# A change to a kernel

A Trainium2 kernel in raw Bass. Each change is traced through the code before it is run; then its result is given, and at the end why.

## The inputs

From the reference program:

~~~python
D_MODEL = 1024
BATCH = 1
SEQ = 512
DEPTH = 2
SWA_Q_HEADS = 8
SWA_KV_HEADS = 2
SWA_HEAD_DIM = 64
WINDOW = 128
ROT_DIM = SWA_HEAD_DIM // 4
ROPE_THETA = 500000.0
GDN_HEADS = 4
GDN_HEAD_DIM = 128
CONV_K = 4
GDN_CHUNK = 64
RET_HEADS = 4
RET_QK_DIM = 256
RET_V_DIM = 512
RET_CHUNK = 128
XPOS_THETA = 10000.0
N_GROUPS = 4
EXPERTS_PER_GROUP = 8
N_EXPERTS = N_GROUPS * EXPERTS_PER_GROUP
TOP_K = 2
D_EXPERT = 512
MOE_BLOCK = 128
EPS = 1e-6
SWA_Q_W = SWA_Q_HEADS * SWA_HEAD_DIM
SWA_KV_W = SWA_KV_HEADS * SWA_HEAD_DIM
GDN_W = GDN_HEADS * GDN_HEAD_DIM
EVEN_SPLITS = (SWA_Q_W, SWA_KV_W, SWA_KV_W, 3 * GDN_W, GDN_W, GDN_HEADS, GDN_HEADS)
EVEN_IN = SWA_Q_W + 2 * SWA_KV_W + 4 * GDN_W + 2 * GDN_HEADS
EVEN_MIX = SWA_Q_W + GDN_W
RET_QK_W = RET_HEADS * RET_QK_DIM
RET_V_W = RET_HEADS * RET_V_DIM
ODD_SPLITS = (RET_QK_W, RET_QK_W, RET_V_W, RET_V_W)
ODD_IN = 2 * RET_QK_W + 2 * RET_V_W
ODD_MIX = RET_V_W
kernel_name = 'hybrid_swa_gdn_retention_hmoe'
def setup_inputs(seed: int = 0) -> dict:
    key = jax.random.key(seed)
    ks = jax.random.split(key, 24)
    f32 = jnp.float32
    n_even = (DEPTH + 1) // 2
    n_odd = DEPTH // 2
    def normal(k, shape, scale):
        return jax.random.normal(k, shape, f32) * scale
    def gain(k, shape):
        return 1.0 + 0.02 * jax.random.normal(k, shape, f32)
    dt = jnp.exp(jax.random.uniform(ks[5], (n_even, GDN_HEADS), f32, np.log(1e-3), np.log(1e-1)))
    return {
        'x': normal(ks[0], (BATCH, SEQ, D_MODEL), 1.0),
        'ln_mix_even': gain(ks[1], (n_even, D_MODEL)),
        'w_in_even': normal(ks[2], (n_even, D_MODEL, EVEN_IN), D_MODEL ** -0.5),
        'conv_w_even': normal(ks[3], (n_even, CONV_K, 3 * GDN_W), CONV_K ** -0.5),
        'a_log_even': jnp.log(jax.random.uniform(ks[4], (n_even, GDN_HEADS), f32, 1.0, 16.0)),
        'dt_bias_even': dt + jnp.log(-jnp.expm1(-dt)),
        'q_gain_even': gain(ks[6], (n_even, SWA_HEAD_DIM)),
        'k_gain_even': gain(ks[7], (n_even, SWA_HEAD_DIM)),
        'sinks_even': normal(ks[8], (n_even, SWA_Q_HEADS), 1.0),
        'gdn_gain_even': gain(ks[9], (n_even, GDN_HEAD_DIM)),
        'w_out_even': normal(ks[10], (n_even, EVEN_MIX, D_MODEL), EVEN_MIX ** -0.5),
        'ln_mix_odd': gain(ks[11], (n_odd, D_MODEL)),
        'w_in_odd': normal(ks[12], (n_odd, D_MODEL, ODD_IN), D_MODEL ** -0.5),
        'w_out_odd': normal(ks[13], (n_odd, ODD_MIX, D_MODEL), ODD_MIX ** -0.5),
        'ln_ffn': gain(ks[14], (DEPTH, D_MODEL)),
        'w_router_group': normal(ks[15], (DEPTH, D_MODEL, N_GROUPS), D_MODEL ** -0.5),
        'b_router_group': normal(ks[16], (DEPTH, N_GROUPS), 0.01),
        'w_router_expert': normal(ks[17], (DEPTH, D_MODEL, N_EXPERTS), D_MODEL ** -0.5),
        'b_router_expert': normal(ks[18], (DEPTH, N_EXPERTS), 0.01),
        'w_gate': normal(ks[19], (DEPTH, N_EXPERTS, D_MODEL, D_EXPERT), D_MODEL ** -0.5),
        'w_up': normal(ks[20], (DEPTH, N_EXPERTS, D_MODEL, D_EXPERT), D_MODEL ** -0.5),
        'w_down': normal(ks[21], (DEPTH, N_EXPERTS, D_EXPERT, D_MODEL), D_EXPERT ** -0.5),
    }
def setup_inputs(seed=0):
    import zlib
    import numpy as np
    out = dict(_drawn_inputs(seed))
    spreads = {}
    factors = {'k_gain_even': 2.751}
    for name, (base, spread) in spreads.items():
        noise = np.random.default_rng([zlib.crc32(name.encode()), seed]).standard_normal(out[name].shape)
        drawn = base * np.exp(spread * noise) if base else spread * noise
        out[name] = jnp.asarray(drawn.astype(out[name].dtype))
    for name, factor in factors.items():
        out[name] = (out[name] * factor).astype(out[name].dtype)
    return out
~~~

## The kernel

This version passes the check below. Parts that the changes do not touch are left out, as marked.

~~~python
from contextlib import ExitStack
import numpy as np
import concourse.bass as bass
from concourse import mybir
F32 = mybir.dt.float32
F32R = mybir.dt.float32r
I32 = mybir.dt.int32
ALU = mybir.AluOpType
ACT = mybir.ActivationFunctionType
AX = mybir.AxisListType.X
P = 128
D = 1024
SEQ = 512
NT = SEQ // P
# ... lines 15 to 21 left out
GH, GD, CONV, CH = 4, 128, 4, 128
LEVELS = 7
HB = CH // 2
# ... lines 25 to 41 left out
    for lv in range(LEVELS - 1):
# ... lines 43 to 71 left out
def program(nc, x, ln_mix_even, w_in_even, conv_w_even, a_log_even, dt_bias_even, q_gain_even, k_gain_even,
# ... lines 73 to 80 left out
    with ctx:
# ... lines 82 to 96 left out
        HT, HT_r = sb_twin("HT", [P, KT, SEQ])
# ... lines 98 to 106 left out
        SCR_N, MIXER_N = 14648, 12600
        CO_AT = SCR_N - n_odd
        SCR, SCR_r = sb_twin("SCR", [P, SCR_N])
        QL, QL_r = sb_twin("QL", [P, SLOT // 4])
        PARAMS = 16 * 7
        PB = [ctx.enter_context(nc.psum_tensor(f"bank{i}", [P, 512], F32)) for i in range(8)]
# ... lines 113 to 120 left out
        def split_mm(pe, out, lhs, rhs, first, last):
            for i, (a, b) in enumerate(((0, 0), (0, 1), (1, 0))):
                mm = pe.matmul(out, lhs[a], rhs[b], start=(first and i == 0), stop=(last and i == 2))
            return mm
# ... lines 125 to 177 left out
                chunks += [[]] * (RING - RAW)
            odd_at[name] = (j, len(chunks))
            chunks.append(odd_w[name])
        c_moe.append(len(chunks))
        chunks += [[]] * (6 * (NE // 2))
        E_SLOTS = RING + 1
# ... lines 184 to 190 stand in the diff
        def weight_pieces(s):
            return SPARE_AT if s == SPARE else [(slice(0, SLOT), ring[:, s, :])]
        def weight_row(s, width, k):
            cols, a = next((cols, a) for cols, a in weight_pieces(s) if cols.start <= k * width < cols.stop)
            return a[:, k * width - cols.start:(k + 1) * width - cols.start]
# ... lines 196 to 214 left out
        S = {}
        def sg(name):
            if name not in S:
                S[name] = sem(name)
            return S[name]
        class Steps:
# ... lines 221 to 226 left out
            def wait(self, n=None):
                self.eng.wait_ge(self.sem, self.n if n is None else n)
            def then(self, ins):
                self(ins)
                self.wait()
# ... lines 232 to 244 left out
        def square_act(act, ph, t):
            x_wait(act, ph, t)
            act.activation(XN[:, t, :], X[:, t, :], ACT.Square, accum_out=sumsq[:, t:t + 1]).then_inc(ss_done, 1)
# ... lines 248 to 251 left out
        def norm_act_out(act, ph, q, ks=range(KT)):
# ... lines 253 to 256 left out
            for k in ks:
                at, bank, gain = norm_at(ph, q, k)
                act.wait_ge(tr_done, 8 * ph + 4 * q + k // 2 + 1)
                act.activation((HTU if ph else HTU0)[at], bank, ACT.Copy, scale=gain).then_inc(tr_out_a, 1)
        def norm_pool(pool, ph, step, tiles=range(NT)):
# ... lines 262 to 272 left out
        def norm_dve_out(dve, ph, q, ks):
            for k in ks:
# ... lines 275 to 278 left out
                dve.scalar_tensor_tensor(HT_r[at], bank, gain, (HTU if ph else HTU0)[at].bitcast(F32), ALU.mult, ALU.subtract).then_inc(tr_out_d, 1)
# ... lines 280 to 330 left out
        def split_kvq_act(act, i):
            c, up, a = kvq_part(i)
            act.wait_ge(w_landed[c], landed(c))
            act.copy(up[:, a], slot_of(c)[:, a]).then_inc(sg("e_upper"), 1)
        def split_kvq_dve(dve, i):
            c, up, a = kvq_part(i)
            dve.wait_ge(sg("e_upper"), i + 1)
            dve.tensor_tensor(ring_r[:, c, a], slot_of(c)[:, a], up[:, a].bitcast(F32), ALU.subtract).then_inc(sg("kvq_lower"), 1)
        def gdn_part(a, n):
            return a.rearrange("p (k s n) -> p k s n", k=KT, s=4)[:, :, n % 4, :]
        def split_gdn_act(act, n):
# ... lines 342 to 350 left out
            act.copy(gdn_part(WU0, n), gdn_part(slot_of(c), n)).then_inc(sg("e_upper"), 1)
        def split_gdn_lower(eng, n):
# ... lines 353 to 356 left out
            eng.tensor_tensor(gdn_part(ring_r[:, c % RING, :], n), gdn_part(slot_of(c), n), gdn_part(WU0, n).bitcast(F32), ALU.subtract).then_inc(sg("e_lower"), 1)
        def oute_part(i):
            return c_oute + i // 4, slice(i % 4 * SLOT // 4, (i % 4 + 1) * SLOT // 4)
        def split_oute_act(act, i):
            c, a = oute_part(i)
            act.wait_ge(sg("d_z"), GH)
            act.wait_ge(w_landed[c % RING], landed(c) - (2 if c == c_oute else 1) * 16 * (3 - i % 4))
            act.copy(ring_r[:, 4 + i // 4, a], slot_of(c)[:, a]).then_inc(sg("e_upper"), 1)
# ... lines 365 to 445 left out
        def attn_act(act, step):
            for n in range(8):
# ... lines 448 to 456 left out
                if n == 3:
# ... lines 458 to 463 left out
                    act.activation(beta.rearrange("p (t h) -> p t h", t=NT), A1[:, :, 772:776], ACT.Exp, scale=-1.0).then_inc(sg("g_by_act"), 1)
# ... lines 465 to 469 left out
            act.copy(kT, PB[6][:, :]).then_inc(sg("a_qt_out"), 1)
            for t in range(NT):
                act.wait_ge(sg("a_qt"), t + 2)
                act.copy(qT[:, :, t * P:(t + 1) * P], qt_bank(t)[:, :].rearrange("p (j q) -> p j q", j=4)).then_inc(sg("a_qt_out"), 1)
# ... lines 474 to 476 left out
            for t in range(NT):
                act.wait_ge(sg("a_max"), t + 1)
                w = slice(0, 256) if t else slice(P, 256)
                for h in range(AH):
                    act.activation(SC[:, h, w], SC[:, h, w], ACT.Exp, bias=a_nmax[:, h:h + 1], accum_out=a_sum[:, h:h + 1]).then_inc(sg("a_exp"), 1)
# ... lines 482 to 490 left out
                for hp in range(4):
                    act.wait_ge(sg("a_pt"), 4 * t + hp + 1)
                    o = PT[:, 2 * hp:2 * hp + 2, w]
                    act.copy(o, PB[4 + hp % 2][:, :].rearrange("p (h n) -> p h n", h=2)[:, :, w]).then_inc(sg("a_pt_out"), 1)
# ... lines 495 to 511 left out
        def attn_dve(dve, step):
# ... lines 513 to 537 left out
            for t in range(NT):
# ... lines 539 to 550 left out
                step.wait()
# ... lines 552 to 556 left out
            step.wait()
            dve.tensor_tensor(GL_col, GL_col, G_col, ALU.subtract).then_inc(sg("g_by_dve"), 1)
# ... lines 559 to 562 left out
            for t in range(NT):
# ... lines 564 to 573 left out
                step.wait()
# ... lines 575 to 592 left out
        t4 = lambda a: a.rearrange("p (t n) -> p t n", t=NT)
# ... lines 594 to 617 left out
        def gproj_act(act, n):
# ... lines 619 to 621 left out
            if s < 3:
# ... lines 623 to 627 left out
                act.copy(xc[:, s, 3:515], g_bank(n)[:, :]).then_inc(sg("d_x"), 1)
            else:
                act.wait_ge(sg("d_z"), h + 1)
                act.activation(zs_at(h), t4(g_bank(n)[:, :]), ACT.Silu).then_inc(sg("d_zs"), 1)
# ... lines 632 to 658 left out
        heads = []
        BLOCKS = dict(TTm="scr", qd="scr", kd="scr", kbg="scr", vb="scr", e_dec="ht", nwT="ht", og="ht", n1="ht", e_decT="ring", eGB="ring")
        for u in range(GH):
# ... lines 662 to 665 left out
            w.update(Tc=half(w["nwT"], 0), TTc=half(w["nwT"], 1), Ec=half(w["og"], 0), Cc=half(w["og"], 1),
                     N1c=t4(n1[:, 0:256]), VN=n1[:, 256:384], St=n1[:, 384:512], o_ss=small(4), o_rs=small(4), A=PB[2 * u], B=PB[2 * u + 1])
# ... lines 668 to 671 left out
        vb_scale, brr, kb_scale, o_scale = g_raw, g_abs, g_e, g_sp
# ... lines 673 to 686 left out
        def kk_bank(h):
            return heads[h].B if h in FIRST else heads[h].A
        def ss_at(h):
            return (PB[7], 8 * h) if h in FIRST else (heads[h - 2].B, 0)
        FIRST, SECOND = (0, 1), (2, 3)
        def nth(h, n=0, of=1):
            return 2 * of * (h // 2) + 2 * n + h % 2 + 1
        def set_free(eng):
            eng.wait_ge(sg("a_y"), NT)
            eng.wait_ge(sg("d_z"), GH)
        def nth_tt(h, lv, of_T=False):
            return (4 * (LEVELS - 2) + 2) * (h // 2) + 4 * (lv - 1) + 2 * of_T + h % 2 + 1
        def at_T(h, r):
            return r if h % 2 == 0 else HALVES[1 - HALVES.index(r)]
# ... lines 701 to 712 stand in the diff
            for j in range(4):
                mm = pe.transpose(yt_bank(t)[:, j * P:(j + 1) * P], XN[:, t, 512 + j:1024:4], ident)
            mm.then_inc(sg("m_tr"), 1)
        def out_product(pe, n, g, j, first, last):
            t, half = n // 2, n % 2
# ... lines 718 to 736 stand in the diff
                pe.wait_ge(sg("a_masked"), 4 * NT)
            if h == 2:
                pe.wait_ge(sg("a_pt_out"), 4 * NT)
                pe.wait_ge(sg("a_y"), NT)
            for t in range(NT):
                mm = pe.matmul(heads[h].A[:, t * P:(t + 1) * P], g_val[:, 4 * t + h:4 * t + h + 1].to_broadcast([P, P]), const("cum"), start=True, stop=True)
            mm.then_inc(sg("d_gb"), 1)
        def norms_pe(pe, h):
# ... lines 745 to 747 left out
            if h >= 2:
                pe.wait_ge(sg("d_T"), nth(h - 2, 0, LEVELS))
            H, (bank, at) = heads[h], ss_at(h)
# ... lines 751 to 766 left out
        def kq_pe(pe, h):
            if h == 0:
                g_left_bank(pe, 15)
            if h == 1:
                pe.wait_ge(sg("d_ss_out"), 2)
# ... lines 772 to 777 left out
        def kv_pe(pe, h):
# ... lines 779 to 781 left out
            if h == 1:
                pe.wait_ge(sg("d_kq_out"), 2)
# ... lines 784 to 789 left out
            mm.then_inc(sg("d_kv"), 1)
        def gdn_early_pe(pe):
            for h in FIRST:
                norms_pe(pe, h)
            for h in FIRST:
# ... lines 795 to 800 stand in the diff
                pe.wait_ge(sg("d_T"), nth(h, 0, LEVELS))
                pe.wait_ge(*pair_stage("growth", h))
                for t in range(NT):
                    for r in HALVES:
                        mm = pe.matmul(sq(H.A, r, t), H.Cc[r, t, :], const("diag")[r, :], start=True, stop=True)
                mm.then_inc(sg("d_n1"), 1)
            def level_in(hs, lv):
# ... lines 808 to 811 left out
                pe.wait_ge(sg("d_T"), nth(hs[1], lv, LEVELS))
                for t in range(NT):
                    last = {}
# ... lines 815 to 820 left out
                for h in hs:
                    last[h].then_inc(sg("d_n1"), 1)
            def level_out(hs, lv):
                if lv == 0:
                    return
                pe.wait_ge(sg("d_n1_out"), nth(hs[1], lv - 1, LEVELS - 1))
                pe.wait_ge(sg("d_Tm"), nth(hs[1], lv - 1, LEVELS - 1))
                for t in range(NT):
                    last = {}
                    for h in hs:
                        H = heads[h]
                        for r in HALVES[0:1 if lv == LEVELS - 1 else 2]:
                            a = at_T(h, r)
                            last[h] = pe.matmul(sq(H.A, r, t, 1), H.Tc[a, t, :], H.N1c[a, t, :], start=True, stop=True)
                for h in hs:
                    last[h].then_inc(sg("d_tt"), 1)
# ... lines 837 to 852 stand in the diff
                if n == 0:
                    pe.wait_ge(sg("d_w_out"), h + 1)
                    pe.wait_ge(sg("d_qd"), h + 1)
                    pe.matmul(H.A[:, 0:GD], H.TTm[:, n, :], H.vb[:, n, :], start=True, stop=True).then_inc(sg("d_v"), 1)
                    return
# ... lines 858 to 873 stand in the diff
                for t in range(NT):
                    mm = pe.transpose(heads[h].A[:, t * P:(t + 1) * P], zs_at(h)[:, t, :], ident)
                mm.then_inc(sg("d_zt"), 1)
            def each(f, hs, *a):
                for h in hs:
                    f(h, *a)
            for lv in range(LEVELS):
                level_in(FIRST, lv)
                if lv == 0:
                    for f in (gates_pe, kq_pe, norms_pe):
                        for h in FIRST if f is kq_pe else SECOND:
# ... lines 885 to 887 left out
                if lv in (5, 6):
                    (kk_pe, kq_pe)[lv - 5](pe, SECOND[0])
                level_out(FIRST, lv)
                if lv == 2:
                    kv_pe(pe, 1)
                if lv in (5, 6):
                    (kk_pe, kq_pe)[lv - 5](pe, SECOND[1])
            each(inverse_out, FIRST)
            for lv in range(LEVELS):
                n = lv - 1
# ... lines 898 to 922 stand in the diff
            act.wait_ge(sg("d_silu"), 3 * h + 3)
            if h == 2:
                set_free(act)
            step.then(act.activation(heads[h].sq_q, t4(CV[h][:, 0, :]), ACT.Square))
            act.activation(heads[h].sq_k, t4(CV[h][:, 1, :]), ACT.Square).then_inc(sg("d_sq"), 1)
        def decay_act(act, h):
            act.wait_ge(*pair_stage("diff", h))
            e = heads[h].e_dec
            act.activation(e, e, ACT.Exp).then_inc(sg("d_exp"), 1)
        def growth_act(act, h):
            act.wait_ge(*pair_stage("diff", h))
            act.activation(heads[h].eGB, t4(heads[h].A[:, :]), ACT.Exp).then_inc(sg("d_exp"), 1)
        def decayT_act(act, h):
            act.wait_ge(*pair_stage("max", h))
            e = heads[h].e_decT
            act.activation(e, e, ACT.Exp, scale=-1.0).then_inc(sg("d_exp"), 1)
# ... lines 939 to 943 left out
        def gdn_act(act, step):
            def scaled(h):
# ... lines 946 to 952 left out
                for t in range(NT):
# ... lines 954 to 956 left out
                    if t < NT - 1:
                        step(act.activation(H.kd[:, t, :], kT[:, t * P:(t + 1) * P], ACT.Copy, scale=kd_scale[:, c]))
                    if t == NT - 1:
                        step.wait()
                    last = act.activation(H.vb[:, t, :], vT[:, t * P:(t + 1) * P], ACT.Copy, scale=vb_scale[:, b])
                    if t < NT - 1:
                        step(last)
                last.then_inc(sg("d_scaled"), 1)
            def level(h, lv):
                if lv == 0:
                    return
                H = heads[h]
                r = at_T(h, lo) if lv == LEVELS - 1 else slice(None)
                act.wait_ge(sg("d_n1"), nth(h | 1, lv, LEVELS))
                act.copy(H.N1c[r], t4(H.A[r, 0:NT * HB])).then_inc(sg("d_n1_out"), 1)
# ... lines 972 to 995 stand in the diff
            for lv in range(LEVELS):
                each(level, FIRST, lv)
                if lv == 0:
                    for h in SECOND:
                        squares_act(act, h, step)
                    for h in FIRST:
                        decayT_act(act, h)
                    for f in (decay_act, growth_act, decayT_act):
                        for h in SECOND:
# ... lines 1005 to 1007 left out
            each(inverse_out, FIRST)
            for lv in range(LEVELS):
                n = lv - 1
                each(level, SECOND, lv)
                if 0 <= n < NT:
# ... lines 1013 to 1035 stand in the diff
                    pool.wait_ge(sg("d_rs"), 2)
                    set_free(pool)
                    for H in heads:
                        step(pool.memset(H.TTm[hi, :, lo], 0.0))
                    step.wait()
                    pool.wait_ge(sg("d_eg"), 2)
                pool.wait_ge(sg("d_ss_out"), 2 * g + 2)
                for s in (1, 0):
# ... lines 1044 to 1054 left out
                    else:
                        pool.tensor_scalar(scale_cols(o_scale, g), a, GD ** -0.5, None, ALU.mult).then_inc(sg("d_rs"), 1)
            for h, H in enumerate(heads):
                pool.wait_ge(sg("d_oss"), h + 1)
                step.then(pool.tensor_scalar(H.o_rs, H.o_ss, 1.0 / GD, EPS, ALU.mult, ALU.add))
                pool.tensor_tensor(H.o_rs, H.o_rs, mhalf[:, 0:4], ALU.pow).then_inc(sg("d_ors"), 1)
        def gates_dve_(dve, h, step):
            H = heads[h]
            if h == 0:
                dve.wait_ge(sg("d_z"), GH)
# ... lines 1065 to 1067 left out
            dve.tensor_scalar(H.e_dec, H.e_decT, 0.0, None, ALU.min).then_inc(sg("d_gaps"), 1)
        def norms_out_dve(dve, h):
            dve.wait_ge(sg("d_ss"), 2 if h in FIRST else h + 1)
            bank, at = ss_at(h)
            dve.tensor_copy(n_ss[:, 8 * h:8 * h + 8], bank[:, at:at + 8]).then_inc(sg("d_ss_out"), 1)
# ... lines 1073 to 1083 left out
        def products_dve(dve, h, step):
            H = heads[h]
            table = lambda name: const(name)[:, None, :].to_broadcast([P, NT, HB])
            step.wait()
# ... lines 1088 to 1092 left out
            step.wait()
            dve.tensor_tensor(H.Cc, H.Ec, table("level0"), ALU.mult).then_inc(sg("d_T"), 1)
            dve.wait_ge(sg("d_T"), nth(h, 0, LEVELS))
            if h % 2 == 0:
                dve.tensor_tensor(H.Tc, table("diag"), H.Cc, ALU.subtract).then_inc(sg("d_Tm"), 1)
                return
            step(dve.tensor_tensor(H.Tc[hi], table("diag")[lo], H.Cc[lo], ALU.subtract))
            step.wait()
            dve.tensor_tensor(H.Tc[lo], table("diag")[hi], H.Cc[hi], ALU.subtract).then_inc(sg("d_Tm"), 1)
# ... lines 1102 to 1111 left out
        def gdn_dve(dve, step):
            bc = lambda name, n=P: const(name)[:, None, :].to_broadcast([P, NT, n])
            sq4 = lambda bank, n=0: t4(bank[:, n * NT * HB:(n + 1) * NT * HB])
            def part(a, lv, side):
                return a.rearrange("p t n -> p (t n)").rearrange("p (b s m) -> p b s m", s=2, m=1 << lv)[:, :, side, :]
            def split_oute(i):
                c, a = oute_part(i)
                dve.wait_ge(sg("e_upper"), E_OUT + i + 1)
                dve.tensor_tensor(ring_r[:, c % RING, a], slot_of(c)[:, a], ring_r[:, 4 + i // 4, a].bitcast(F32), ALU.subtract).then_inc(sg("e_lower"), 1)
# ... lines 1121 to 1123 left out
            def later(h):
                H = heads[h]
                dve.wait_ge(*pair_stage("diff", h))
                dve.tensor_tensor(H.e_decT, H.e_decT, bc("later"), ALU.max).then_inc(sg("d_gaps"), 1)
            def scores(h):
# ... lines 1129 to 1131 left out
                dve.tensor_tensor(H.e_decT, H.e_decT, t4(kq_bank(h)[:, :]), ALU.mult).then_inc(sg("d_kq_out"), 1)
            def rest(h):
                H = heads[h]
                dve.wait_ge(*pair_stage("growth", h))
                dve.tensor_tensor(H.qd[:, 1:, :], t4(CV[h][:, 0, :])[:, 1:, :], H.eGB[:, 1:, :], ALU.mult).then_inc(sg("d_qd"), 1)
            def level_mask(h, lv):
                H = heads[h]
                dve.wait_ge(sg("d_n1"), nth(h | 1 if lv else h, lv, LEVELS))
                if lv == 0:
                    dve.wait_ge(sg("d_Tm"), nth(h, 0, LEVELS - 1))
                if lv < LEVELS - 2:
                    step(dve.tensor_tensor(H.Cc, H.Ec, bc(f"level{lv + 1}", HB), ALU.mult))
            def level_out(h, lv):
                H = heads[h]
                if lv:
                    dve.wait_ge(sg("d_tt"), nth_tt(h | 1, lv))
                    dve.wait_ge(sg("d_T"), nth(h, lv, LEVELS))
                step.wait()
                b = sq4(H.A, min(lv, 1))
                if lv == LEVELS - 1:
                    dve.tensor_scalar(H.TTm[lo, :, hi], b[lo], -1.0, None, ALU.mult).then_inc(sg("d_inv"), 1)
                elif lv == LEVELS - 2:
                    step.then(dve.tensor_tensor(H.TTm[lo, :, lo], H.TTc[lo], b[lo], ALU.subtract))
                    dve.tensor_tensor(H.TTm[hi, :, hi], H.TTc[hi], b[hi], ALU.subtract).then_inc(sg("d_T"), 1)
                elif lv == 0:
                    dve.tensor_tensor(H.TTc, bc("diag", HB), b, ALU.subtract).then_inc(sg("d_T"), 1)
                else:
                    new = part(H.TTc, lv, 1)
                    dve.tensor_tensor(new, new, part(b, lv, 1), ALU.subtract).then_inc(sg("d_T"), 1)
# ... lines 1161 to 1170 stand in the diff
                    dve.wait_ge(sg("d_kv_new"), nth(h, n, NT - 1))
                    if n == 0:
                        dve.tensor_copy(H.St, H.A[:, GD:2 * GD]).then_inc(sg("d_S"), 1)
                        return
                    dve.wait_ge(sg("d_S"), nth(h, n - 1, NT - 1))
                    dve.scalar_tensor_tensor(H.St, H.St, H.eGB[:, n, P - 1:P], H.A[:, GD:2 * GD], ALU.mult, ALU.add).then_inc(sg("d_S"), 1)
            def gated(h):
                H = heads[h]
                dve.wait_ge(sg("d_ors"), h + 1)
                for t in range(NT):
                    step(dve.scalar_tensor_tensor(H.og[:, t, :], H.og[:, t, :], H.o_rs[:, t:t + 1], gdn_gain, ALU.mult, ALU.mult))
                step.wait()
                dve.wait_ge(sg("d_zt"), h + 1)
                dve.tensor_tensor(zs_at(h), H.og, t4(H.A[:, :]), ALU.mult).then_inc(sg("d_y"), 1)
            def each(f, hs, *a):
                for h in hs:
                    f(h, *a)
            set_free(dve)
            for lv in range(LEVELS):
# ... lines 1190 to 1204 left out
                if lv == 3:
                    dve.wait_ge(sg("d_scales"), 2)
                    for h in SECOND:
                        row_scale_dve(dve, h, step)
                if lv == 4:
                    dve.wait_ge(sg("d_rs"), 3)
                    each(rest, SECOND)
                if lv in (5, 6):
                    products_dve(dve, lv - 3, step)
            for lv in range(LEVELS):
                n = lv - 1
                each(level_mask, SECOND, lv)
                each(level_out, SECOND, lv)
                each(level_T, SECOND, lv)
                if lv == 0:
# ... lines 1220 to 1237 stand in the diff
        raw_at = (mixed + 8192, 0)
        def raw(l, t):
            a = raw_at[l] + t % 2 * 1024
            return SCR[:, a:a + 1024].rearrange("p (k n) -> p k n", k=KT)
        def oute_pe(pe):
            pe.wait_ge(sg("d_y"), GH)
# ... lines 1244 to 1251 stand in the diff
                if n >= 6:
                    pe.wait_ge(resid, n - 1)
                router_pe(pe, 0, n)
                for g in (1,) if n in EARLY else (0, 1):
                    for j in range(4):
                        mm = out_product(pe, n, g, j, g + j == 0, g == 1 and j == 3)
                mm.then_inc(sg("m_out"), 1)
# ... lines 1259 to 1261 left out
        def oute_act(act):
            for t in range(NT):
                out_upper(act, 1, t)
        def oute_dve(dve, step):
# ... lines 1266 to 1268 left out
            for n in range(8):
                t, half = n // 2, n % 2
                dve.wait_ge(sg("m_out"), n + 1)
                xs = X[:, t, half * 512:(half + 1) * 512]
                dve.tensor_tensor(xs, xs, out_bank(n)[:, :], ALU.add).then_inc(resid, 1)
# ... lines 1274 to 1278 left out
        PAIRS = NE // 2
# ... lines 1280 to 1322 left out
        def moe_wait(l, name, value):
            if by := route_of(name):
                return sg(by), l * len(ROUTE[by]) + ROUTE[by].index(name) + value
            return moe_sem(l, name), value + l * PER_LAYER.get(name, 0)
# ... lines 1327 to 1388 left out
        def router_act(act, l):
            ph = 2 * l + 1
            act.wait_ge(*((sg("r_tr"), NT * RH) if l else (sg("m_tr"), NT)))
            def upper(t):
                act.wait_ge(rstd_done, NT * ph + t + 1)
                act.activation(by_ktile(XNU[:, t, :]), by_column(X[:, t, :]), ACT.Copy, scale=rstd[:, t:t + 1]).then_inc(moe_sem(l, "xn_upper"), 1)
            for t in range(NT):
# ... lines 1396 to 1398 left out
                raw_out(act, act.copy, l, t, 0).then_inc(tr_out_a, 1)
# ... lines 1400 to 1407 left out
        def lower_dve(dve, l, t):
            dve.wait_ge(*moe_wait(l, "xn_upper", t + 1))
            dve.scalar_tensor_tensor(by_ktile(XN_r[:, t, :]), by_column(X[:, t, :]), rstd[:, t:t + 1], by_ktile(XNU[:, t, :].bitcast(F32)),
                                     ALU.mult, ALU.subtract).then_inc(moe_sem(l, "xn_lower"), 1)
# ... lines 1412 to 1453 left out
        def sums_act(act, l):
            act.copy(before_r, const("before"))
            act.copy(ones_r, ones).then_inc(moe_sem(l, "rexp"), 1)
# ... lines 1457 to 1472 left out
        def first_choice(dve, l, step, ts):
            first_of = const("first")[:, None, :].to_broadcast([P, 2 * NG, EPG])
            lg, le, gap_of, oh1 = LG[:, ts, 0:NG], by_group(LG[:, ts, NG:NR]), POSM[:, ts, :], M1[:, ts, :]
            step.wait()
            group = step(dve.tensor_reduce(gmax[:, ts], lg, AX, ALU.max))
            expert = step(dve.tensor_reduce(m1g[:, ts, :], le, AX, ALU.max))
            step.wait(group)
# ... lines 1480 to 1484 left out
            step.wait(expert)
            expert = step(dve.tensor_tensor(by_group(gap_of), le, of_group(m1g[:, ts, :]), ALU.subtract))
            if ts is HEAD_T:
                step.wait(group)
# ... lines 1489 to 1596 left out
        def gather_one(pe, bank, part, t, k, j, stop=False):
# ... lines 1598 to 1683 left out
        def experts_pe(pe, l):
            ms = lambda n: moe_sem(l, n)
            mw = lambda n, v: moe_wait(l, n, v)
            last = PAIRS - 1
# ... lines 1688 to 1695 left out
            def up(i, n):
# ... lines 1697 to 1783 left out
            with pe.If(n_most > SLOTS):
                with pe.Fori(1, SEQ // SLOTS) as b:
                    with pe.Fori(0, PAIRS) as i:
                        n = (b - 1) * PAIRS + i
                        def wait(name):
                            pe.wait_ge(*over_wait(l, name, n))
                            alone(pe)
# ... lines 1791 to 1814 left out
        def experts_act(act, l, step):
            ms = lambda n: moe_sem(l, n)
            mw = lambda n, v: moe_wait(l, n, v)
            last = PAIRS - 1
# ... lines 1819 to 1862 left out
        def experts_dve(dve, l, step):
            ms = lambda n: moe_sem(l, n)
            mw = lambda n, v: moe_wait(l, n, v)
            last = PAIRS - 1
# ... lines 1867 to 2033 left out
        QR, KR = (two(s_(1024)) for _ in range(2))
        QL_, KL_ = (two(SCR_r[:, a:a + 1024]) for a in (0, 1024))
# ... lines 2036 to 2047 left out
        QU_, KU_ = (two(SCR_r[:, s_.n - a:s_.n - a + 1024]) for a in (2048, 1024))
# ... lines 2049 to 2241 left out
        def ret_act(act, step):
# ... lines 2243 to 2245 left out
            def z_out(h, t):
                act.wait_ge(sg("r_z"), NT * h + t + 1)
                act.activation(ZS[:, t, :], PB[4 + t % 2][:, :], ACT.Silu, scale=rstd[:, t:t + 1]).then_inc(sg("r_zs"), 1)
            def yt_out(h, t):
                act.wait_ge(sg("r_tr"), NT * h + t + 1)
                act.copy(YTr[:, t], PB[6 + t % 2][:, :].rearrange("p (j q) -> p j q", j=4)).then_inc(sg("r_yt"), 1)
            for h in range(RH):
                split_act(act, at("z", h))
                for t in range(NT):
                    act.wait_ge(sg("r_v"), NT * h + t + 1)
                    act.activation(VO[:, t, :], PB[4 + t % 2][:, :], ACT.Copy, scale=rstd[:, t:t + 1]).then_inc(sg("r_v_out"), 1)
                    if t in (1, 2):
# ... lines 2258 to 2260 left out
                        act.copy(*((QU_, QR) if t == 1 else (KU_, KR))).then_inc(sg("r_ah"), 1)
                for kt in range(NT):
                    act.wait_ge(sg("r_at"), NT * h + kt + 1)
                    act.copy(AUs[kt], ATr[kt]).then_inc(sg("r_ah"), 1)
                z_out(h, 0)
                split_act(act, at("qk", h + 1) if h < RH - 1 else at("out", h))
                for t in range(NT):
                    act.wait_ge(sg("r_o"), NT * h + t + 1)
                    step.then(act.activation(OY[:, t, :], PB[t][:, :], ACT.Square, accum_out=r_ss[:, t:t + 1]))
                    act.copy(OY[:, t, :], PB[t][:, :]).then_inc(sg("r_o_out"), 1)
# ... lines 2271 to 2291 left out
        def ret_dve(dve, step):
            dve.wait_ge(tables_in, 32)
            cs, sn = const_odd_("xcos"), const_odd_("xsin")
            def rotate(h, which, rtmp=rtmp):
                for s, R in which:
# ... lines 2297 to 2302 left out
                    step.wait()
                    step(dve.tensor_tensor(R[:, 0, :], rtmp[0], rtmp[1], ALU.subtract))
                    dve.tensor_tensor(R[:, 1, :], rtmp[2], rtmp[3], ALU.add).then_inc(sg("r_rot"), 1)
                    step.wait()
                    dve.wait_ge(sg("r_rot"), 2 * h + s + 1)
            def yt_lower(h, t):
                dve.wait_ge(sg("r_yt"), NT * h + t + 1)
                dve.tensor_tensor(YTl[:, t], PB[6 + t % 2][:, :].rearrange("p (j q) -> p j q", j=4), YTr[:, t].bitcast(F32), ALU.subtract).then_inc(sg("r_ytl"), 1)
# ... lines 2311 to 2317 left out
            step.wait()
            def v_lower(h, t):
                dve.wait_ge(sg("r_v_out"), NT * h + t + 1)
                dve.scalar_tensor_tensor(VL[:, t, :], PB[4 + t % 2][:, :], rstd[:, t:t + 1], VO[:, t, :].bitcast(F32), ALU.mult, ALU.subtract).then_inc(sg("r_vl"), 1)
# ... lines 2322 to 2326 left out
            for h in range(RH):
                for t in range(NT) if h else range(2, NT):
                    if t >= 2:
                        dve.wait_ge(sg("r_ah"), 6 * h + t - 1)
                        low, whole, up = (QL_, QR, QU_) if t == 2 else (KL_, KR, KU_)
                        dve.tensor_tensor(low, whole, up.bitcast(F32), ALU.subtract).then_inc(sg("r_al"), 1)
# ... lines 2333 to 2336 left out
                for kt in range(NT):
                    dve.wait_ge(sg("r_ah"), 6 * h + kt + 3)
                    dve.tensor_tensor(AL[kt], ATr[kt], AUs[kt].bitcast(F32), ALU.subtract).then_inc(sg("r_al"), 1)
# ... lines 2340 to 2367 left out
        for h in range(GH):
            released[gdn_at[h]] = (sg("d_z"), h + 1)
        for j, name in enumerate(odd_order):
            released[odd_at[name][1]] = left[j]
        for s in range(RING):
            n = max(m for m in range(E_CHUNKS) if home(0, m) == s)
# ... lines 2374 to 2380 stand in the diff
            return [left[odd_at[last][0]]]
        stored = sem("stored")
        R_END = (0, R_EVEN, R_MOE0, R_ODD, R_MOE1)[upto]
        block = ctx.enter_context(nc.Block())
        @block.sync
        def _(sp):
# ... lines 2387 to 2393 left out
            def load(c):
# ... lines 2395 to 2397 left out
                elif c == c_oute + 1:
                    sp.wait_ge(*pair_stage("kq", 3))
                    sp.wait_ge(sg("d_qd"), GH)
# ... lines 2401 to 2561 left out
~~~

## The check

Each version is built for the chip and then run in the instruction-level simulator with its race detector on. The run must end, and the outputs must be finite and agree with the reference within bounds. A version can fail by a data race, a semaphore race, a deadlock, NaN or inf, wrong values, a read of memory that it has not written, or a refusal by the build. The simulator fills memory that was never written with NaN and refuses most reads of bytes that still belong to an earlier tile.

## Change 1, to the kernel above

~~~diff
--- before.py
+++ after.py
@@ -184,7 +184,7 @@
         E_CHUNKS = 6 * (NE // 2)
         SPARE = RING
         HOMES = ((2, 4, 5, 0, 1, 3, SPARE), (3, 4, 5, 1, 0, SPARE, 2))
-        FIRST_LOADS = ((6, 0, 5, 1, 2, 3, 4), (0, 1, 2, 3, 5, 4, 6))
+        FIRST_LOADS = ((0, 5, 6, 1, 2, 3, 4), (0, 1, 2, 3, 5, 4, 6))
         def home(l, n):
             return HOMES[l][n % E_SLOTS]
         SPARE_AT = [(slice(0, 2048), SCR[:, MIXER_N:SCR_N]), (slice(2048, 3072), QL[:, :]), (slice(3072, SLOT), CE[:, ce["chunk"][0]:ce["rsin"][1]])]
@@ -701,12 +701,20 @@
         def sq(bank, r, t, n=0):
             return bank[r, (n * NT + t) * HB:(n * NT + t + 1) * HB]
         YT = [[SCR_r[:, mixed + a:mixed + a + 2048].rearrange("p (j n) -> p j n", j=4) for a in (4096 * g, 4096 * g + 2048)] for g in range(2)]
+        YT_AHEAD = [SCR_r[:, MIXER_N + a:MIXER_N + a + 1024].rearrange("p (t j q) -> p t j q", t=2, j=4) for a in (0, 1024)]
+        AHEAD_T, LATER_T = (0, 2), (1, 3)
+        def yt(g, t):
+            if g == 0 and t in AHEAD_T:
+                return [a[:, AHEAD_T.index(t)] for a in YT_AHEAD]
+            return [a[:, :, t * P:(t + 1) * P] for a in YT[g]]
+        def nth_part(g, t):
+            return 4 * g + ((AHEAD_T + LATER_T).index(t) if g == 0 else t) + 1
         def yt_bank(t):
             return PB[(4, 6)[t % 2]]
         def y_transposed(g, t):
             return (yt_bank(t)[:, :] if g else XN[:, t, 0:512]).rearrange("p (k q) -> p k q", k=4)
         def out_bank(n):
-            return PB[n if n < 4 else (4, 5, 4, 7)[n - 4]]
+            return PB[(0, 1, 2, 3, 4, 7, 4, 5)[n]]
         def out_transposed(pe, t):
             if t >= 2:
                 pe.wait_ge(sg("m_tr_d"), NT + t - 1)
@@ -718,19 +726,19 @@
             w = [ring_r[:, i, :].rearrange("p (k n) -> p k n", k=4) for i in (4 + g, (c_oute + g) % RING)]
             if n == 1 - g:
                 pe.wait_ge(sg("e_lower"), E_OUT - E_KVQ + 4 * g + j + 1)
-            return split_mm(pe, out_bank(n)[:, :], [a[:, j, t * P:(t + 1) * P] for a in YT[g]],
+            return split_mm(pe, out_bank(n)[:, :], [a[:, j, :] for a in yt(g, t)],
                             [a[:, j, half * 512:(half + 1) * 512] for a in w], first, last)
         EARLY = (0, 1, 2, 3, 5, 7)
         def early_out(pe, n, j):
             if j == 0:
-                pe.wait_ge(sg("m_tr_d"), {1: 3, 3: 4}.get(n, n // 2 + 1))
+                pe.wait_ge(sg("m_tr_d"), nth_part(0, n // 2))
             out_product(pe, n, 0, j, j == 0, False)
         def out_upper(act, g, t):
             act.wait_ge(*((sg("m_tr"), t + 1) if g else (sg("a_y"), t + 1)))
-            act.copy(YT[g][0][:, :, t * P:(t + 1) * P], y_transposed(g, t)).then_inc(sg("m_tr_a"), 1)
+            act.copy(yt(g, t)[0], y_transposed(g, t)).then_inc(sg("m_tr_a"), 1)
         def out_lower(dve, g, t):
-            up, low = (a[:, :, t * P:(t + 1) * P] for a in YT[g])
-            dve.wait_ge(sg("m_tr_a"), 4 * g + t + 1)
+            up, low = yt(g, t)
+            dve.wait_ge(sg("m_tr_a"), nth_part(g, t))
             dve.tensor_tensor(low, y_transposed(g, t), up.bitcast(F32), ALU.subtract).then_inc(sg("m_tr_d"), 1)
         def gates_pe(pe, h):
             if h == 0:
@@ -795,6 +803,14 @@
                 gates_pe(pe, h)
             for h in FIRST:
                 kk_pe(pe, h)
+        def o_of(h):
+            return (PB[3][:, 0:GD], PB[3][:, GD:2 * GD], PB[5][:, 0:GD], PB[3][:, 0:GD])[h]
+        def o_pair(h):
+            return 1 if h in FIRST else h
+        def w_bank(h):
+            return PB[(1, 3, 5, 3)[h]]
+        def T_of(h):
+            return heads[h].B[:, 0:NT * HB] if h in FIRST else PB[5][:, (h - 2) * NT * HB:(h - 1) * NT * HB]
         def gdn_pe(pe):
             def first_level(h):
                 H = heads[h]
@@ -837,16 +853,16 @@
                 for h in hs if lv < LEVELS - 1 else ():
                     H = heads[h]
                     if lv == 1:
-                        pe.wait_ge(*((sg("d_ss_out"), h + 3) if h in FIRST else (sg("d_kq_out"), h + 1)))
+                        pe.wait_ge(*((sg("d_ss_out"), h + 3) if h in FIRST else (sg("d_kq_out"), 3)))
                     for t in range(NT):
                         for r in HALVES:
-                            mm = pe.matmul(sq(H.B, r, t), H.N1c[r, t, :], H.Tc[r, t, :], start=True, stop=True)
+                            mm = pe.matmul(sq(T_of(h), r, t), H.N1c[r, t, :], H.Tc[r, t, :], start=True, stop=True)
                     mm.then_inc(sg("d_tt"), 1)
             def inverse_out(h):
                 H = heads[h]
                 pe.wait_ge(sg("d_inv"), h + 1)
                 for t in range(1, NT):
-                    mm = pe.matmul(H.B[:, t * P:(t + 1) * P], H.kbg[:, t, :], H.TTm[:, t, :], start=True, stop=True)
+                    mm = pe.matmul(w_bank(h)[:, t * P:(t + 1) * P], H.kbg[:, t, :], H.TTm[:, t, :], start=True, stop=True)
                 mm.then_inc(sg("d_w"), 1)
             def step_in(h, n):
                 H = heads[h]
@@ -858,16 +874,21 @@
                 pe.wait_ge(sg("d_S"), nth(h, n - 1, NT - 1))
                 pe.matmul(H.A[:, 0:GD], H.TTm[:, n, :], H.vb[:, n, :], start=True, stop=False)
                 pe.matmul(H.A[:, 0:GD], H.nwT[:, n, :], H.St, start=False, stop=True).then_inc(sg("d_v"), 1)
-                pe.wait_ge(sg("d_o_out"), nth(h, n - 1, NT))
-                pe.matmul(H.B[:, 0:GD], H.qd[:, n, :], H.St, start=True, stop=False)
+                if h in SECOND:
+                    queries_in(h, n)
+            def queries_in(h, n):
+                pe.wait_ge(sg("d_o_out"), nth(o_pair(h), n - 1, NT))
+                pe.matmul(o_of(h), heads[h].qd[:, n, :], heads[h].St, start=True, stop=False)
             def step_out(h, n):
                 H = heads[h]
                 pe.wait_ge(sg("d_v_out"), nth(h, n, NT))
                 if n == 0:
                     pe.wait_ge(sg("d_kq_out"), h + 1)
+                if n and h in FIRST:
+                    queries_in(h, n)
                 if n < NT - 1:
                     pe.matmul(H.A[:, GD:2 * GD], H.kd[:, n, :], H.VN, start=True, stop=True).then_inc(sg("d_kv_new"), 1)
-                pe.matmul(H.B[:, 0:GD], H.e_decT[:, n, :], H.VN, start=(n == 0), stop=True).then_inc(sg("d_o"), 1)
+                pe.matmul(o_of(h), H.e_decT[:, n, :], H.VN, start=(n == 0), stop=True).then_inc(sg("d_o"), 1)
             def z_transposed(h):
                 pe.wait_ge(sg("d_v_out"), nth(h, NT - 1, NT))
                 pe.wait_ge(sg("d_zs"), h + 1)
@@ -898,25 +919,30 @@
                 level_in(SECOND, lv)
                 if 0 <= n < NT:
                     each(step_in, FIRST, n)
+                if lv >= 3:
+                    early_out(pe, 1, lv - 3)
                 if lv == LEVELS - 1:
                     z_transposed(0)
                 level_out(SECOND, lv)
                 if 0 <= n < NT:
                     each(step_out, FIRST, n)
+                if lv >= 3:
+                    if lv == 3:
+                        pe.wait_ge(sg("d_kq_out"), 4)
+                    early_out(pe, 5, lv - 3)
             z_transposed(1)
+            pe.wait_ge(sg("d_o_out"), nth(1, NT - 1, NT))
             each(inverse_out, SECOND)
-            pe.wait_ge(sg("d_o_out"), nth(1, NT - 1, NT))
             for n in range(NT):
                 each(step_in, SECOND, n)
-                early_out(pe, 1 + n // 2 * 2, 2 * (n % 2))
+                if n % 2 == 0:
+                    pe.wait_ge(sg("d_y"), n // 2 + 1)
+                early_out(pe, n // 2 * 2, 2 * (n % 2))
                 each(step_out, SECOND, n)
-                early_out(pe, 1 + n // 2 * 2, 2 * (n % 2) + 1)
+                early_out(pe, n // 2 * 2, 2 * (n % 2) + 1)
             each(z_transposed, SECOND)
-            for n in (0, 2, 5):
-                if n == 5:
-                    pe.wait_ge(sg("d_o_out"), nth(2, NT - 1, NT))
-                elif n % 2 == 0:
-                    pe.wait_ge(sg("d_y"), n // 2 + 1)
+            for h, n in ((2, 7), (3, 3)):
+                pe.wait_ge(sg("d_o_out"), nth(h, NT - 1, NT))
                 for j in range(4):
                     early_out(pe, n, j)
         def squares_act(act, h, step):
@@ -972,24 +998,28 @@
             def inverse_out(h):
                 H = heads[h]
                 act.wait_ge(sg("d_w"), h + 1)
-                act.activation(H.nwT[:, 1:, :], t4(H.B[:, :])[:, 1:, :], ACT.Copy, scale=-1.0).then_inc(sg("d_w_out"), 1)
+                act.activation(H.nwT[:, 1:, :], t4(w_bank(h)[:, :])[:, 1:, :], ACT.Copy, scale=-1.0).then_inc(sg("d_w_out"), 1)
             def step_in(h, n):
                 H = heads[h]
                 act.wait_ge(sg("d_v"), nth(h, n, NT))
                 act.copy(H.VN, H.A[:, 0:GD]).then_inc(sg("d_v_out"), 1)
             def step_out(h, n):
                 H = heads[h]
-                act.wait_ge(sg("d_o"), nth(h, n, NT))
-                act.activation(H.og[:, n, :], H.B[:, 0:GD], ACT.Copy, scale=o_scale[:, 4 * h + n:4 * h + n + 1]).then_inc(sg("d_o_out"), 1)
+                act.wait_ge(sg("d_o"), nth(o_pair(h), n, NT))
+                act.activation(H.og[:, n, :], o_of(h), ACT.Copy, scale=o_scale[:, 4 * h + n:4 * h + n + 1]).then_inc(sg("d_o_out"), 1)
+            def out_square(h, t):
+                H = heads[h]
+                act.wait_ge(sg("d_o_out"), nth(h, t, NT))
+                if t:
+                    step.wait()
+                last = act.activation(H.e_dec[:, t, :], H.og[:, t, :], ACT.Square, accum_out=H.o_ss[:, t:t + 1])
+                if t < NT - 1:
+                    step(last)
+                else:
+                    last.then_inc(sg("d_oss"), 1)
             def out_squares(h):
-                H = heads[h]
-                act.wait_ge(sg("d_o_out"), nth(h, NT - 1, NT))
                 for t in range(NT):
-                    last = act.activation(H.e_dec[:, t, :], H.og[:, t, :], ACT.Square, accum_out=H.o_ss[:, t:t + 1])
-                    if t < NT - 1:
-                        step(last)
-                        step.wait()
-                last.then_inc(sg("d_oss"), 1)
+                    out_square(h, t)
             def each(f, hs, *a):
                 for h in hs:
                     f(h, *a)
@@ -1013,23 +1043,21 @@
                     each(step_in, FIRST, n)
                 if 0 <= n < NT:
                     each(step_out, FIRST, n)
-                if lv == LEVELS - 2:
-                    for t in range(2):
+                if lv == 1:
+                    for t in AHEAD_T:
                         out_upper(act, 0, t)
                 if lv:
                     split_oute_act(act, lv - 1)
-                if lv == LEVELS - 2:
-                    out_squares(0)
-            for t in range(2, NT):
-                out_upper(act, 0, t)
+                if lv >= LEVELS - 2:
+                    out_squares(lv - LEVELS + 2)
             each(inverse_out, SECOND)
-            out_squares(1)
             for n in range(NT):
                 each(step_in, SECOND, n)
                 each(step_out, SECOND, n)
+                each(out_square, SECOND, n)
                 if n < 2:
+                    out_upper(act, 0, LATER_T[n])
                     split_oute_act(act, 6 + n)
-            each(out_squares, SECOND)
         def gdn_pool(pool, step):
             for g in range(2):
                 if g:
@@ -1161,10 +1189,10 @@
             def level_T(h, lv):
                 H = heads[h]
                 if 0 < lv < LEVELS - 1:
-                    dve.wait_ge(sg("d_tt"), nth_tt(h, lv, True))
+                    dve.wait_ge(sg("d_tt"), nth_tt(h if h in FIRST else 3, lv, True))
                     dve.wait_ge(sg("d_Tm"), nth(h, lv - 1, LEVELS - 1))
                     new = part(H.Tc, lv, 0)
-                    dve.tensor_tensor(new, new, part(sq4(H.B), lv, 0), ALU.subtract).then_inc(sg("d_Tm"), 1)
+                    dve.tensor_tensor(new, new, part(t4(T_of(h)), lv, 0), ALU.subtract).then_inc(sg("d_Tm"), 1)
             def step_out(h, n):
                 H = heads[h]
                 if n < NT - 1:
@@ -1220,18 +1248,17 @@
                     each(scores, SECOND)
                 if 0 <= n < NT:
                     each(step_out, FIRST, n)
-                if lv == LEVELS - 2:
-                    for t in range(2):
+                if lv == 1:
+                    for t in AHEAD_T:
                         out_lower(dve, 0, t)
                 if lv > 1:
                     split_oute(lv - 2)
-            for t in range(2, NT):
-                out_lower(dve, 0, t)
             gated(0)
+            gated(1)
             for n in range(NT):
                 each(step_out, SECOND, n)
-                if n == 2:
-                    gated(1)
+                if n < 2:
+                    out_lower(dve, 0, LATER_T[n])
                 if n < 3:
                     split_oute(5 + n)
             each(gated, SECOND)
@@ -1244,8 +1271,6 @@
             for t in range(2):
                 out_transposed(pe, t)
             pe.wait_ge(sg("d_o_out"), nth(3, NT - 1, NT))
-            for j in range(4):
-                early_out(pe, 7, j)
             for n in range(8):
                 t, half = n // 2, n % 2
                 pe.wait_ge(sg("m_tr_d"), 5 + t)
@@ -2374,7 +2399,7 @@
             released[c_moe[0] + E_CHUNKS - RING + (s - c_moe[0]) % RING] = freed(0, n % 6, n // 6 + 1)
         def first_release(l, s):
             if l == 0:
-                return [(sg("d_inv"), GH) if s == SPARE else (sg("d_y"), GH) if s in (2, 3) else (sg("m_out"), 8)]
+                return [(sg("m_out"), 5) if s == SPARE else (sg("d_y"), GH) if s in (2, 3) else (sg("m_out"), 8)]
             if s == SPARE:
                 return [(sg("r_at"), NT * RH), left[odd_at["qk", RH - 1][0]]]
             last = {3: ("v", RH - 1), 0: ("out", RH - 1), 2: ("out", RH - 1)}.get(s, ("z", RH - 1))
~~~

### Trace

1. Hunks in order.
- `FIRST_LOADS[0]` now starts 0, 5, 6 instead of 6, 0, 5.
- `YT_AHEAD` (SCR columns MIXER_N to SCR_N) holds the g=0 split of tiles 0 and 2; `nth_part` renumbers `m_tr_a` and `m_tr_d`.
- `out_bank` swaps 5 and 7: n=5 uses bank 7, n=7 uses bank 5.
- `o_of`, `o_pair`, `w_bank` and `T_of` move the GDN outputs, w and T products. Banks 1 and 7 become free sooner.
- PE: `queries_in` moves into `step_out` for FIRST; `early_out` 1 and 5 run inside the second level loop, then 0 and 2, then 7 and 3.
- ACT: `out_square` per step, `out_upper` at lv 1 and at n<2. DVE: `gated(1)` moves up, and `out_lower` moves likewise.
- `level_T` waits for head 3's T product. `oute_pe` loses `early_out(pe, 7, j)`. SPARE release becomes `(sg("m_out"), 5)`.

2. YT_AHEAD shapes. Does it fit? SCR_N − MIXER_N = 14648 − 12600 = 2048; two pieces of 1024 = 2·4·128 fill it exactly. `yt(0,2)` gives [P,4,128], as `y_transposed` does. Upper goes through `SCR_r`, and the lower operand uses `bitcast(F32)` as before. Legal for ACT and DVE in SBUF.

3. Can the SPARE weights overwrite YT_AHEAD early? SPARE_AT covers the same SCR columns. Its last readers are the g=0 products for t=0 (n=0,1) and t=2 (n=4,5). n=0,1,5 are in EARLY; n=4 runs in `oute_pe` with `for g in (1,) if n in EARLY else (0, 1)`. `m_out` reaches 5 after n=4's last product, and MATMULs complete in program order, so every reader is done. Does the load order stall? Chunks 0 and 5 go to homes 2 and 3 (`d_y` GH), 6 to SPARE (`m_out` 5), the others `m_out` 8: monotone, and no GDN wait depends on them. The earlier tenant of the tail: its lines are not printed; attention has finished by then (`set_free` waits on `a_y`).

4. Part numbers. ACT order is t=0, 2 (lv 1), then 1, 3. `(0,2,1,3).index` gives 1, 2, 3, 4 for those; DVE uses the same order. `early_out` waits: n=1 → 1, n=5 → 2, n=0 → 1, n=2 → 3, n=7 → 4, n=3 → 3. g=1 gives 5+t, matching `5 + t` in `oute_pe`.

5. T products of heads 2 and 3 now share bank 5, columns 0:256 and 256:512. Does DVE read while PE writes? `level_T` waits `nth_tt(3, lv, True)`, the last T increment of the level, so both products are complete. PE's next write waits `d_Tm` nth(hs[1], lv−1), after DVE's head-3 read. At lv 1 the bank's old data is head 2's kq, released by `d_kq_out` 3. Each product is one start=True, stop=True matmul, so clearing the bank's written bits harms nothing.

6. FIRST outputs share bank 3. The Trainium skill's PSUM page says a starting matmul clears the written bits of the whole bank on its quadrants. Does head 1's start cut head 0's sum? For n=1, `step_out(0)` issues `queries_in` (start), kd into bank 0, then e_decT with start=False; only then does head 1 start. Each group closes before the next begins. ACT reads after `nth(1, n, 4)` = 2n+2, so after both; PE's next `queries_in` waits `d_o_out` for 2n, both reads of step n−1. At n=0 the bank held head 1's w, and `step_in(1,0)` waits `d_w_out` 2 first. Closed by the `o_pair` lines.

7. Does the delayed `queries_in` read a newer St? The St update for n waits on `d_kv_new` of n, which comes from the kd matmul issued after `queries_in`. PE completes matmuls in order, so it reads the old St.

8. SECOND: w of head 2 in bank 5, head 3 in bank 3. PE waits `d_o_out` 8 before `inverse_out`, which frees bank 3; `d_inv` 3 follows DVE's last `level_T` at lv 5, which frees bank 5. Outputs land in banks 5 and 3 after `d_w_out` 3 and 4. Their open groups see no other start there: between them come banks 3 or 5 of the other head, A banks and bank 0 or 2.

9. Early accumulations. Bank 1 opens at lv 3: its last user was head 0's w, read before `d_w_out` 1. Bank 7 opens after `d_kq_out` 4, and T, w and o of head 3 have left it. Banks 0 and 2 open after `d_y` 1 and 2, when `gated` has read the z transposes. Bank 5 (n=7) opens after `d_o_out` 15, bank 3 (n=3) after 16. Each stays untouched in the printed lines until `oute_pe`, whose transposes use banks 4 and 6.

10. Deadlock? At lv 3 PE's `early_out(1, 0)` waits for DVE's `out_lower` (lv 1) and `split_oute(0)` (lv 2); at lv 6, j=3 needs `split_oute(3)`, done at lv 5. Each lies one level behind. n=1 still comes first and carries the `e_lower` waits; n=0 carries those for g=1. DVE's `gated(1)` needs `z_transposed(1)`, which PE issues before any SECOND step, and `d_oss` 2 from ACT at lv 6. FIRST `step_out` on ACT waits for head 1's `d_o`, which needs ACT's earlier `step_in` and no later ACT work. No cycle.

11. `out_square`: t>0 does `step.wait()` first, so t=3's `d_oss` comes after the other columns have landed. Heads 2 and 3 increment in order, as pool's `h + 1` expects.

12. LATER_T writes into YT[0] happen at SECOND n=0 and 1, later than the old writes at lv 5 and after the loop, so any aliased FIRST block is already dead.

13. Final bank swap. In `oute_pe`, n=5 ends in bank 7 and n=7 in bank 5. n=6 reuses bank 4 after `resid` 5, which covers n=4. Does `router_pe` touch bank 5 between n=5 and n=7? Its banks are left out, so this cannot be settled; no printed line shows such a use.

14. Weighing: no fault was found. The riskiest new access is YT_AHEAD lying under the SPARE weights, closed by `(sg("m_out"), 5)`; next is the shared bank 3, closed by `queries_in` running inside `step_out` with `o_pair`. The unseen router banks leave some doubt, which would show as a race or wrong values. The forecast is a pass.

Verdict before the run: it passes the check (chance of passing: 76 in 100).

### Result

The version passed the check. It also gave the right result on a Trainium2 chip.

## Why change 1 passed

A near version failed with a data race:

~~~text
RaceCondition: Single-core race (core 0)
WRITE(HT) without proper synchronization with prior op READ(HT) which is PE instruction #1247, but this WRITE is only synchronized with PE instructions through #1246.
Prior Instruction I-7116 :  PE Matmult wait:S[d_o_out]>=2 out=[dt.float32@bank3_set:[[512, 128], [1, 128]]] in=[dt.float32@HT_set+1920:[[4096, 128], [1, 128]], dt.float32@SCR_set+2016:[[14648, 128], [1, 128]]] start_tensor_calc=True stop_tensor_calc=False tile_size=(128, 128) tile_position=(0, 0) 
[cut]
~~~

From that version to this one:

~~~diff
--- before.py
+++ after.py
@@ -885,8 +885,8 @@
                 if n == 0:
                     pe.wait_ge(sg("d_kq_out"), h + 1)
+                if n and h in FIRST:
+                    queries_in(h, n)
                 if n < NT - 1:
                     pe.matmul(H.A[:, GD:2 * GD], H.kd[:, n, :], H.VN, start=True, stop=True).then_inc(sg("d_kv_new"), 1)
-                if n and h in FIRST:
-                    queries_in(h, n)
                 pe.matmul(o_of(h), H.e_decT[:, n, :], H.VN, start=(n == 0), stop=True).then_inc(sg("d_o"), 1)
             def z_transposed(h):
~~~

The easiest place to break is the state `H.St`. DVE overwrites it, and its only wait on PE there is `dve.wait_ge(sg("d_kv_new"), nth(h, n, NT - 1))`, whose increment sits on the kd matmul. In this version `queries_in(h, n)`, which reads `heads[h].St`, is issued before the kd matmul. The Trainium skill's TensorE page says MATMULs complete in program order, so `d_kv_new` covers the query read as well.

The near version put `queries_in` after the kd matmul. Its message fits: PE #1247 waits `d_o_out>=2`, which is `nth(1, 0, NT)`, for n=1. It writes the first 128 columns of bank 3, which is `o_of(0)`, and reads HT, the block family of `n1`, whose slice is `St`. The write is ordered only through #1246, likely the kd matmul. The writer's instruction is cut; it is likely the `scalar_tensor_tensor` into `H.St`, waiting `d_kv_new` ≥ 3.

The rule comes from code and message: a matmul's increment covers that matmul and the matmuls before it on the PE queue, not those issued after it.

Keeping `queries_in` inside `step_out`, as the near version also did, keeps the shared bank 3 sound: head 0's start, kd and `e_decT` products are all issued before head 1's start. The near version on a chip: not run.

The trace in hindsight. The forecast was right. Step 7 decided it: kd is "issued after `queries_in`", so `d_kv_new` covers the read of `St`, exactly the order the near version lost. Step 6 closed the other risk, two accumulation groups in bank 3; its counts 2n and 2n+2 recount correctly, as do 8, 15 and 16 in steps 8 and 9. No step that bears on the verdict proved false; in step 10, "one level behind" holds for the `split_oute` waits, while `out_lower` at lv 1 lies two levels behind lv 3. Step 3 (earlier tenant of the SCR tail), step 12 (aliased blocks) and step 13 (`router_pe` banks) rested on left-out lines; the pass settles those doubts for this version's run. In step 8, bank 5 is also closed directly by PE's `d_Tm` wait in `level_out`, which reaches 24 at the last level.

To carry over. When a matmul that reads a buffer is moved along the PE queue, check that it stays ahead of the matmul whose increment releases that buffer's next writer.
